# A change to a kernel

A Trainium2 kernel in raw Bass. Each change is traced through the code before it is run; then its result is given, and at the end why.

## The inputs

From the reference program:

~~~python
D_MODEL = 1024
BATCH = 1
SEQ = 1024
DEPTH = 1
D_RNN = 512
N_RNN_BLOCKS = 8
RNN_BLOCK = D_RNN // N_RNN_BLOCKS
CONV_WIDTH = 4
LRU_C = 8.0
N_HEADS = 8
HEAD_DIM = 64
D_ATTN = N_HEADS * HEAD_DIM
N_IDX_HEADS = 8
IDX_DIM = 64
MAX_TOPK = 256
Q_BLOCK = 128
D_MIX = D_RNN + D_ATTN
SPLITS = (D_RNN, D_RNN, D_ATTN, HEAD_DIM, HEAD_DIM, D_ATTN, N_IDX_HEADS * IDX_DIM, IDX_DIM, N_IDX_HEADS)
D_IN = sum(SPLITS)
EPS = 1e-6
kernel_name = "hymba_rglru_dsa_adaln_block"
_drawn_inputs = setup_inputs
def setup_inputs(seed: int = 0) -> dict:
    key = jax.random.key(seed)
    ks = jax.random.split(key, 16)
    f32 = jnp.float32
    x = jax.random.normal(ks[0], (BATCH, SEQ, D_MODEL), f32)
    c = jax.random.normal(ks[1], (BATCH, D_MODEL), f32)
    norm_g = 1.0 + 0.02 * jax.random.normal(ks[2], (DEPTH, D_MODEL), f32)
    ada_w = jax.random.normal(ks[3], (DEPTH, D_MODEL, 3 * D_MODEL), f32) * (0.5 * D_MODEL ** -0.5)
    ada_b = 0.02 * jax.random.normal(ks[4], (DEPTH, 3 * D_MODEL), f32)
    w_in = jax.random.normal(ks[5], (DEPTH, D_MODEL, D_IN), f32) * (D_MODEL ** -0.5)
    conv_w = jax.random.normal(ks[6], (DEPTH, CONV_WIDTH, D_RNN), f32) * (CONV_WIDTH ** -0.5)
    conv_b = 0.02 * jax.random.normal(ks[7], (DEPTH, D_RNN), f32)
    lru_wx = jax.random.normal(ks[8], (DEPTH, N_RNN_BLOCKS, RNN_BLOCK, RNN_BLOCK), f32) * (RNN_BLOCK ** -0.5)
    lru_bx = 0.02 * jax.random.normal(ks[9], (DEPTH, D_RNN), f32)
    lru_wa = jax.random.normal(ks[10], (DEPTH, N_RNN_BLOCKS, RNN_BLOCK, RNN_BLOCK), f32) * (RNN_BLOCK ** -0.5)
    lru_ba = 0.02 * jax.random.normal(ks[11], (DEPTH, D_RNN), f32)
    a_c = jax.random.uniform(ks[12], (DEPTH, D_RNN), f32, 0.9, 0.999)
    a0 = a_c ** (1.0 / LRU_C)
    lru_a = jnp.log(a0) - jnp.log1p(-a0)
    w_out = jax.random.normal(ks[13], (DEPTH, D_MIX, D_MODEL), f32) * (D_MIX ** -0.5)
    final_g = 1.0 + 0.02 * jax.random.normal(ks[14], (D_MODEL,), f32)
    return {"x": x, "c": c, "norm_g": norm_g, "ada_w": ada_w, "ada_b": ada_b, "w_in": w_in,
            "conv_w": conv_w, "conv_b": conv_b, "lru_wx": lru_wx, "lru_bx": lru_bx,
            "lru_wa": lru_wa, "lru_ba": lru_ba, "lru_a": lru_a, "w_out": w_out, "final_g": final_g}
def setup_inputs(seed=0):
    import zlib
    import numpy as np
    out = dict(_drawn_inputs(seed))
    spreads = {}
    factors = {'norm_g': 8.0, 'conv_b': 3.405, 'lru_bx': 39.484, 'lru_ba': 41.867, 'final_g': 8.875}
    for name, (base, spread) in spreads.items():
        noise = np.random.default_rng([zlib.crc32(name.encode()), seed]).standard_normal(out[name].shape)
        drawn = base * np.exp(spread * noise) if base else spread * noise
        out[name] = __import__('jax').numpy.asarray(drawn.astype(out[name].dtype))
    for name, factor in factors.items():
        out[name] = (out[name] * factor).astype(out[name].dtype)
    return out
~~~

## The kernel

This version passes the check below. Parts that the changes do not touch are left out, as marked.

~~~python
from contextlib import ExitStack
import concourse.bass as bass
from concourse import mybir
F32 = mybir.dt.float32
F32R = mybir.dt.float32r
BF16 = mybir.dt.bfloat16
F16 = mybir.dt.float16
I32 = mybir.dt.int32
P = 128
S = 1024
D = 1024
KC = D // P
NT = S // P
HALF = 512
HD = 64
NH = 8
D_RNN = 512
CT = D_RNN // P
CONV = 4
LRU_C = 8.0
TOPK = 256
EPS = 1e-6
BIG = 3.0e38
MOD_GROUPS = [(0, KC // 2), (KC // 2, KC)]
SEARCH_BITS = 31
COL = dict(xr=0, gr=512, q=1024, kv=1536, ga=1664, qi=2176, kiwi=2688)
D_IN = 2760
TILES = [("kiwi", 0, 72)] + [("qi", p, P) for p in range(4)]
for _ct in range(CT):
    TILES += [("xr", _ct, P), ("gr", _ct, P)]
TILES += [("gate", 0, P), ("kv", 0, P)] + [("q", p, P) for p in range(4)] + [("ga", p, P) for p in range(4)]
NJ = len(TILES)
J = {(kind, n): j for j, (kind, n, _) in enumerate(TILES)}
STEPS = {j: 1 if t[0] == "gate" else KC for j, t in enumerate(TILES)}
SLAB = {}
for _j, (_kind, _n, _w) in enumerate(TILES):
    if _kind != "gate":
        SLAB[_j] = len(SLAB)
SLAB_TILE = {w: j for j, w in SLAB.items()}
NW = len(SLAB)
SLAB_BUF = {w: w if w < 4 else (w - 1) % 3 for w in range(NW)}
SLAB_PREV = {w: max([v for v in range(w) if SLAB_BUF[v] == SLAB_BUF[w]], default=None) for w in range(NW)}
FIRST = 3
PROJ_PAIR = {j: j if j < FIRST else (j + 1) % 2 for j in range(NJ)}
PROJ_PREV = {j: max([i for i in range(j) if PROJ_PAIR[i] == PROJ_PAIR[j]], default=None) for j in range(NJ)}
PICK = [7, 6, 5, 4, 3, 2]
ACT_COLS = 3
PAIRS = ((7, 2), (6, 3), (5, 4))
UNITS = [(i, h) for h in range(NH) for a, b in PAIRS for i in (a, b)]
def keys_of(i):
    return (i + 1) * P
SCORE_OFF = {i: sum(keys_of(t) for t in range(2, i)) for i in range(2, NT)}
BIAS_OFF = {i: sum(keys_of(t) for t in range(i)) for i in range(NT)}
RAW_KINDS = ("kiwi", "qi", "kv", "q")
RAW_USE = [j for j, t in enumerate(TILES) if t[0] in RAW_KINDS]
EVAC = {j: n for n, j in enumerate(j for j, t in enumerate(TILES) if t[0] not in ("xr", "gr"))}
QS = [j for j in RAW_USE if TILES[j][0] in ("qi", "q")]
ATT = [1, 0, 4, 7, 6, 5, 3, 2]
LAG_T = 1
LAG_PV = LAG_T + 2
LAG_O = LAG_T + 3
LAG_Y = LAG_T + 10
LAG_OUT = LAG_T + 12
LAST_STEP = 64 + LAG_OUT
MASK_ORDER = (3, 4, 5, 0, 1, 2)
CMP_AT = {0: 4, 1: 5, 2: 0, 3: 1, 4: 2}
TIE_AT = {2: (3, 4), 3: (5,), 4: (0,), 5: (1,), 6: (2,)}
FLIP_AT = {3 + n: c for n, c in enumerate(MASK_ORDER)}
RANK_AT = {4 + n: c for n, c in enumerate(MASK_ORDER)}
BIAS_AT = {5 + n: c for n, c in enumerate(MASK_ORDER)}
WO_START = 10
OUT_START = 20
PIECES = {g: [2 * (g - OUT_START), 2 * (g - OUT_START) + 1] for g in range(OUT_START, 2 * OUT_START - LAG_OUT)}
PIECES.update({g: [g - LAG_OUT] for g in range(2 * OUT_START - LAG_OUT, LAST_STEP)})
PIECES.update({LAST_STEP - 8 + n: [56 + o] for n, o in enumerate((0, 1, 4, 5, 2, 3, 6, 7))})
HEAD_UNITS = 2 * len(PICK)
FIRST_US = dict(PE=32.0, ACT=61.0, DVE=62.0, POOL=44.0, SP=44.0)
FIRST_STEP_US = (3.7, 0.06, 0.7)
EVAC_LAG = 2.5
SPLIT_US = 3.9
COUNT_A_US = (1.38, 1.27, 1.16)
COUNT_US = (0.98, 0.84, 0.71)
OWN_US = 0.45
UPDATE_US = 0.48
UPDATE_LAG = 0.8
TABLE = {"silu": "silu", "sig": "sigmoid", "decay": "sigmoid", "root": "sqrt"}
def stages():
    work = {}
    def add(engine, event, us, rank, *after):
        work[event] = (engine, us, rank, [a if isinstance(a[0], tuple) else (a, 0.1) for a in after])
    raw_use = [j for j, t in enumerate(TILES) if t[0] in RAW_KINDS]
    stacks = [j for j, t in enumerate(TILES) if t[0] in ("qi", "q")]
    for j, (kind, n, _) in enumerate(TILES):
        w = SLAB.get(j)
        for k in range(STEPS[j]):
            need = []
            if k == 0:
                if w is None or w > FIRST:
                    need.append(("split", w) if w is not None else ("gacc", KC - 1))
                if PROJ_PREV[j] is not None:
                    before = TILES[PROJ_PREV[j]][:2]
                    need.append({"xr": ("conv", before[1], 3), "gr": ("silu", before[1]), "qi": ("after", PROJ_PREV[j]), "kiwi": ("after", PROJ_PREV[j])}.get(before[0], ("evac", PROJ_PREV[j])))
            if j or k:
                need.append((("kstep", j, k - 1) if k else ("kstep", j - 1, STEPS[j - 1] - 1), 0.0))
            add("PE", ("kstep", j, k), 1.8 if kind == "gate" else FIRST_STEP_US[j] if j < FIRST else 1.37, 10, *need)
        done = (("kstep", j, STEPS[j] - 1), EVAC_LAG if kind in ("q", "ga") else 0.2)
        rnn_free = [("rnn", c, 4) for c in range(CT) if J["gr", c] < j]
        if kind not in ("xr", "gr"):
            need = [done] + (rnn_free[-1:] if kind in RAW_KINDS else [])
            if kind in RAW_KINDS and raw_use.index(j):
                need.append(("after", raw_use[raw_use.index(j) - 1]))
            if kind == "qi" and stacks.index(j):
                need.append(("stack", stacks[stacks.index(j) - 1]))
            if (kind, n) == ("q", 0):
                need += [("vtr",), ("after", J["gate", 0])]
            if kind == "kv":
# ... lines 117 to 186 left out
    add("POOL", ("bias01",), 1.2, 6, ("sum", last))
    for c in range(len(PICK)):
        add("DVE", ("nonneg", c), 0.3 + keys_of(PICK[c]) / 960, 2, (("causal",), -0.5 * (len(PICK) - 1 - c)), *([(("nonneg", c - 1), 0.0)] if c else []))
    add("DVE", ("prep",), 3.5, 2, ("nonneg", len(PICK) - 1))
    add("ACT", ("sign",), 3.0, 2, (("prep",), -2.5))
    for it in range(SEARCH_BITS):
# ... lines 193 to 222 left out
        start, _, _, event = min(first.values())
        engine, us = work[event][:2]
# ... lines 225 to 237 left out
ORDER = stages()
SLOT, PAIR, BEFORE = {}, {}, {}
# ... lines 240 to 244 left out
XT_BANK = [u % 4 if u < KC else 2 + u % 4 for u in range(2 * KC)]
IDX_SLOTS = max(SLOT["idx", u] for u in range(len(UNITS))) + 1
def pt_ring():
    uses = {}
    for g in range(LAST_STEP + 1):
        if g >= LAG_Y and (g - LAG_Y) % 8 == 0 and (g - LAG_Y) // 8 < NT:
            uses["Y", (g - LAG_Y) // 8, 0] = len(uses)
        if LAG_T <= g < 64 + LAG_T:
            i = ATT[(g - LAG_T) // 8]
            for b in range((keys_of(i) + HALF - 1) // HALF):
                uses["T", g - LAG_T, b] = len(uses)
    return uses
PT_USE = pt_ring()
def use_t(use):
    return sum(what == "T" and u < use for (what, n, b), u in PT_USE.items())
def last_t(g):
    return max(u for (what, n, b), u in PT_USE.items() if what == "T" and n == g)
PT_BY_USE = {u: key for key, u in PT_USE.items()}
def layer_kernel(nc, x, small, ada_w, ada_b, w_tiles, lru_wx, lru_wa, w_out, final_g, out):
    ALU = mybir.AluOpType
    ACT = mybir.ActivationFunctionType
    X = mybir.AxisListType.X
    with ExitStack() as ctx:
        def sem(name):
            return ctx.enter_context(nc.semaphore(name))
# ... lines 270 to 272 left out
        def region(size):
            at = free[0]
            free[0] += size
            assert free[0] <= end, (free[0], end)
            return at
        def sb(name, at, shape, dt=F32):
            t = nc.alloc_sbuf_tensor_at(name, shape, dt, offset=at)
            return t
        R_H = region(65536)
# ... lines 282 to 287 left out
        R_W = region(24576)
# ... lines 289 to 295 left out
        R_Q = region(32768)
        x_sb = sb("x_sb", R_Q, [P, NT, D])
        qs = sb("qs", R_Q, [P, NH, S], F32R)
        w_raw.append(sb("w_raw3", R_Q + 6 * 4096, [P, KC, P]))
        w_lo.append(sb("w_lo3", R_Q + 6 * 4096, [P, KC, P], F32R))
        w_hi.append(sb("w_hi3", R_Q + 7 * 4096, [P, KC, P], F32R))
        R_K = region(8192)
        key_hi = sb("key_hi", R_K, [P, S], F32R)
        key_lo = sb("key_lo", R_K + 4096, [P, S], F32R)
        R_V = region(4096)
        lru_w = sb("lru_w", R_V, [P, 2, CT, P])
        v_pair = sb("v_pair", R_V, [P, NT, P], F32R)
        R_S = region(4 * sum(keys_of(i) for i in range(2, NT)))
# ... lines 309 to 312 left out
        R_B = region(2 * sum(keys_of(i) for i in range(NT)))
# ... lines 314 to 317 left out
        R_R = region(12288)
# ... lines 319 to 335 left out
        R_YR = region(16384)
        R_GA = region(16384)
# ... lines 338 to 342 left out
        R_G = region(4096)
# ... lines 344 to 359 left out
        def tiny(n, dt=F32):
            used[0] += n
            assert used[0] <= 224
            t = tinies[:, used[0] - n:used[0]]
            return t if dt == F32 else t.bitcast(dt)
# ... lines 365 to 388 left out
        pairs = [ctx.enter_context(nc.psum_tensor(f"pair{b}", [P, 2 * HALF], F32)) for b in range(4)]
        psum = [pairs[b // 2][:, (b % 2) * HALF:(b % 2 + 1) * HALF] for b in range(8)]
        proj_ps = ((0, 1), (2, 3), (4, 5))
        flipped = psum[3].bitcast(BF16)
        rank_banks = (psum[5], psum[7])
        own_miss = psum[7][:, 0:len(PICK) - ACT_COLS].bitcast(I32)
        low, carry = (psum[7][:, ACT_COLS * n:ACT_COLS * (n + 1)].bitcast(I32) for n in (2, 3))
        small_in = sem("small_in")
        x_in = [sem(f"x_in{t}") for t in range(NT)]
# ... lines 398 to 464 left out
        rank_ps = sem("rank_ps")
        bias_ok = sem("bias_ok")
        wo_hi_ok = sem("wo_hi_ok")
        yr_hi_ok = sem("yr_hi_ok")
# ... lines 469 to 471 left out
        fg_in = sem("fg_in")
        yr_ok = sem("yr_ok")
        att_ps = sem("att_ps")
# ... lines 475 to 498 left out
        def bank(b, w=HALF):
            return psum[b][:, 0:w]
        def prob_of(g):
            return (prob[0], prob[1], prob_late if g >= 16 else prob_early)[g % 3]
        def out_bank(ti, half):
            return bank(3) if ti < NT - 1 else bank(4 + half)
        def f32(ap):
            return ap.bitcast(F32)
        def slab_use(w):
            return sum(SLAB_BUF[v] == SLAB_BUF[w] for v in range(w + 1))
        block = ctx.enter_context(nc.Block())
        @block.sync
        def _(sp):
            def load_slab(w):
                kind, n, width = TILES[SLAB_TILE[w]]
                c0 = COL[kind] + n * P
                if w == FIRST:
                    sp.wait_ge(xt_ps, 2 * KC)
                if SLAB_PREV[w] is not None:
                    sp.wait_ge(proj_done, SLAB_TILE[SLAB_PREV[w]] + 1)
                src = w_tiles[:, KC * c0:KC * (c0 + width)].rearrange("p (k c) -> p k c", k=KC)
                sp.dma_start(w_raw[SLAB_BUF[w]][:, :, 0:width], src).then_inc(w_in_s[SLAB_BUF[w]], 16)
            sp.dma_start(sm[:, :], small).then_inc(small_in, 16)
            def load_x(t):
                sp.dma_start(x_sb[:, t, :], x[t * P:(t + 1) * P, :]).then_inc(x_in[t], 16)
            def load_ada(k, n):
                src = ada_w[k * P:(k + 1) * P, 0:2 * D].rearrange("p (b m) -> p b m", b=2)
                sp.dma_start(ada[k][n][:, :, :], src[:, :, n * (D // 2):(n + 1) * (D // 2)]).then_inc(ada_in[k][n], 16)
# ... lines 527 to 545 left out
            for o in ORDER["SP"]:
                if o[0] == "load":
                    load_slab(o[1])
                if o[0] == "stack":
# ... lines 550 to 554 left out
                    if kind in ("kiwi", "kv"):
                        s = keyi_dup if kind == "kiwi" else key_dup
                        sp.dma_start(f32(key_hi[64:128, :]), f32(key_hi[0:64, :])).then_inc(s, 16)
                        sp.dma_start(f32(key_lo[64:128, :]), f32(key_lo[0:64, :])).then_inc(s, 16)
                    else:
                        even, odd = 2 * n, 2 * n + 1
                        for dst, src in ((qs[0:64, even, :], half_hi[0:64, :]), (qs[64:128, odd, :], half_hi[64:128, :])):
                            sp.dma_start(f32(dst), f32(src)).then_inc(stacked, 16)
                        if kind == "qi":
                            sp.wait_ge(halves_ok, RAW_USE.index(o[1]) + 1)
                        for dst, src in ((qs[64:128, even, :], half_lo[0:64, :]), (qs[0:64, odd, :], half_lo[64:128, :])):
                            sp.dma_start(f32(dst), f32(src)).then_inc(stacked, 16)
                if o[0] == "adag":
# ... lines 568 to 575 left out
            for m in range(KC):
                sp.dma_start(wo_raw[:, m, :], w_out[m * P:(m + 1) * P, :]).then_inc(wo_in[m], 16)
            sp.wait_ge(bias_ok, len(PICK))
            sp.wait_ge(halves_ok, len(RAW_USE))
            sp.wait_ge(evac_done, len(EVAC))
# ... lines 581 to 599 left out
        def _(pool):
            chained = [0]
            def link(ins):
                chained[0] += 1
                ins.then_inc(pool_c, 1)
                pool.wait_ge(pool_c, chained[0])
# ... lines 606 to 612 left out
            def root(t):
                pool.wait_ge(sq_ok, t + 1)
                link(nc.gpsimd.tensor_scalar(ss[:, t:t + 1], ss[:, t:t + 1], 1.0 / D, EPS, ALU.mult, ALU.add))
                nc.gpsimd.tensor_tensor(rstd[:, t:t + 1], ss[:, t:t + 1], n_half[:, :], ALU.pow).then_inc(rstd_ok, 1)
            def split_slab(w):
                pool.wait_ge(w_in_s[SLAB_BUF[w]], 16 * slab_use(w))
                width = TILES[SLAB_TILE[w]][2]
                if SLAB_PREV[w] is not None:
                    pool.wait_ge(proj_done, SLAB_TILE[SLAB_PREV[w]] + 1)
                src, hi, lo = (t[SLAB_BUF[w]][:, :, 0:width] for t in (w_raw, w_hi, w_lo))
                link(nc.gpsimd.tensor_scalar(hi, src, 1.0, 0.0, ALU.mult, ALU.add))
                nc.gpsimd.tensor_tensor(lo[:, 0:4, :], src[:, 0:4, :], f32(hi)[:, 0:4, :], ALU.subtract)
                nc.gpsimd.tensor_tensor(lo[:, 4:8, :], src[:, 4:8, :], f32(hi)[:, 4:8, :], ALU.subtract).then_inc(w_split, 1)
            def causal(i):
                d = score_sb[:, SCORE_OFF[i] + i * P:SCORE_OFF[i] + keys_of(i)]
                nc.gpsimd.affine_select(out=d, in_=d, compare_op=ALU.is_ge, fill=-BIG, base=0,
                                        pattern=[[-1, P]], channel_multiplier=1).then_inc(masked, 1)
# ... lines 630 to 640 left out
            def after_evac(j):
                kind, n, _ = TILES[j]
                pool.wait_ge(evac_done, EVAC[j] + 1)
                if kind == "kv":
                    pool.wait_ge(slot_done, IDX_SLOTS)
                    nc.gpsimd.tensor_tensor(key_lo[0:64, :], raw[0:64, :], f32(key_hi[0:64, :]), ALU.subtract).then_inc(halves_ok, 1)
                if kind == "q":
                    pool.wait_ge(stacked, 64 * stacks[0])
# ... lines 649 to 694 left out
            def split_yr(ti):
                i = ATT[ti]
                pool.wait_ge(yr_hi_ok, ti + 1)
                t = slice(i * P, (i + 1) * P)
                nc.gpsimd.tensor_tensor(yr_lo[:, :, t], yr[:, :, t], f32(yr_hi[ti % 2][:, :, :]), ALU.subtract).then_inc(yr_ok, 1)
# ... lines 700 to 720 left out
        def _(act):
# ... lines 722 to 725 left out
            def square(t):
                act.wait_ge(x_in[t], 16)
                if t >= 2:
                    act.wait_ge(sq_ok, t - 1)
                nc.scalar.activation((raw, gate_b)[t % 2][:, :], x_sb[:, t, :], ACT.Square, accum_out=ss[:, t:t + 1]).then_inc(sq_ok, 1)
            def copy_xt(u):
                half, k = divmod(u, KC)
                act.wait_ge(xt_ps, u + 1)
                nc.scalar.activation(xt[:, k, half * HALF:(half + 1) * HALF], bank(XT_BANK[u]), ACT.Copy).then_inc(xt_act, 1)
            def modulate(k):
                act.wait_ge(mod_ok, k // (KC // 2) + 1)
                act.wait_ge(xt_act, KC + k + 1)
                shift, scale = mod[:, k:k + 1], mod[:, 8 + k:9 + k]
                nc.scalar.activation(h_hi[:, k, :], xt[:, k, :], ACT.Identity, bias=shift, scale=scale).then_inc(h_hi_ok, 1)
                act.wait_ge(h_hi_ok, k + 1)
                nc.scalar.activation(xt[:, k, :], xt[:, k, :], ACT.Identity, bias=shift, scale=scale).then_inc(h_full, 1)
# ... lines 742 to 753 left out
            def evacuate(j):
# ... lines 755 to 780 left out
                else:
                    if kind == "kiwi":
                        nc.scalar.activation(key_hi[0:64, :], src[0:64, :], ACT.Copy).then_inc(key_hi_ok, 1)
                        ins = nc.scalar.activation(raw[64:width, :], src[64:width, :], ACT.Copy)
                    if kind == "qi":
# ... lines 786 to 789 left out
            def search(it, c):
                if it:
                    act.wait_ge(cand_a, ACT_COLS * (it - 1) + c + 1)
                elif c == 0:
                    act.wait_ge(prep_ok, 1)
                    act.wait_ge(signed, ACT_COLS)
                i = PICK[c]
                nc.scalar.activation(junk[i], score_sb[:, SCORE_OFF[i]:SCORE_OFF[i] + keys_of(i)], ACT.Sign,
                                     bias=cand[:, c:c + 1], scale=-1.0, accum_out=cnt[:, c:c + 1]).then_inc(count_a, 1)
            def compare(c):
                i = PICK[c]
                n = keys_of(i)
                t = bias_sb[:, BIAS_OFF[i]:BIAS_OFF[i] + n]
                nc.scalar.activation(t, score_sb[:, SCORE_OFF[i]:SCORE_OFF[i] + n], ACT.Sign, bias=neg_thr[:, c:c + 1],
                                     scale=sign[:, c:c + 1], accum_out=cnt[:, c:c + 1]).then_inc(compared, 1)
            relus = 0
            for o in ORDER["ACT"]:
                if o[0] == "evac":
                    evacuate(o[1])
                if o[0] == "wi_out":
                    act.wait_ge(wi_ps, 1)
                    nc.scalar.activation(w_idx[:, :], psum[6][:, 0:NT * NH], ACT.Copy, scale=NH ** -0.5).then_inc(wi_ok, 1)
                if o[0] == "relu":
                    i, h = UNITS[o[1]]
# ... lines 814 to 854 left out
                if o[0] == "vcopy":
                    act.wait_ge(v_ps, 1)
                    nc.scalar.activation(v_raw[:, :, :], psum[4][:, :].rearrange("p (c d) -> p c d", d=HD), ACT.Copy)
                    nc.scalar.activation(v_pair[:, :, 0:HD], psum[4][:, :].rearrange("p (c d) -> p c d", d=HD), ACT.Copy).then_inc(v_evac, 1)
                if o[0] == "cmp":
                    nc.scalar.activation(warm[:, :], ones[:, :], ACT.Exp)
                    act.wait_ge(own_thr_ok, 1)
                    compare(o[1])
            def yr_half(ti):
                i = ATT[ti]
                if ti >= 2:
                    act.wait_ge(out_ps, 2 * (ti - 1))
                nc.scalar.activation(yr_hi[ti % 2][:, :, :], yr[:, :, i * P:(i + 1) * P], ACT.Copy).then_inc(yr_hi_ok, 1)
            act.wait_ge(rnn_done, CT)
            for g in range(LAST_STEP + 1):
                if g == OUT_START - 4:
                    act.wait_ge(bias_ok, len(PICK))
                    yr_half(0)
                    yr_half(1)
# ... lines 874 to 877 left out
                if g >= LAG_PV and (g - LAG_PV) % 2 == 0 and (g - LAG_PV) // 2 < 32:
                    q = (g - LAG_PV) // 2
                    act.wait_ge(pv_ps, q + 1)
                    if q >= 2:
                        act.wait_ge(fold_ps, q - 1)
                    nc.scalar.activation(pv_sb[q % 2][:, :, :], psum[2][:, 0:256].rearrange("p (h q) -> p h q", h=2), ACT.Copy).then_inc(pv_ok, 1)
                if LAG_T <= g < 64 + LAG_T:
                    i = ATT[(g - LAG_T) // 8]
# ... lines 886 to 888 left out
                    for b in range((keys_of(i) + HALF - 1) // HALF):
# ... lines 890 to 892 left out
                        nc.scalar.activation(pt_hi[:, 4 * b:4 * b + nc4, hh, :],
                                             psum[use % 2][:, 0:nc4 * P].rearrange("p (c q) -> p c q", q=P), ACT.Copy).then_inc(t_hi, 1)
                if g < 64:
                    i = ATT[g // 8]
# ... lines 897 to 906 left out
                if g in FLIP_AT:
                    k = MASK_ORDER.index(FLIP_AT[g])
                    n = keys_of(PICK[FLIP_AT[g]])
                    act.wait_ge(flip_ps, k + 1)
                    if k >= 2:
# ... lines 912 to 940 left out
        def _(dve):
            chained = [0]
            def link(ins):
                chained[0] += 1
                ins.then_inc(dve_c, 1)
                dve.wait_ge(dve_c, chained[0])
# ... lines 947 to 968 left out
            def normalize(t):
                dve.wait_ge(rstd_ok, t + 1)
                nc.vector.tensor_scalar(x_sb[:, t, :], x_sb[:, t, :], rstd[:, t:t + 1], None, ALU.mult).then_inc(xn_ok, 1)
            def accumulate(k, n):
                g0, g1 = MOD_GROUPS[n]
                v_acc = acc[:, :].rearrange("p (b m) -> p b m", b=2)[:, :, g0 * P:g1 * P]
                dve.wait_ge(ada_in[k][n], 16)
                if k == 0:
                    dve.wait_ge(c_ok, 1)
                    nc.vector.tensor_scalar(v_acc, ada[k][n][:, :, :], c_act[:, k:k + 1], None, ALU.mult).then_inc(acc_ok[n], 1)
                else:
                    dve.wait_ge(acc_ok[n], k)
                    nc.vector.scalar_tensor_tensor(v_acc, ada[k][n][:, :, :], c_act[:, k:k + 1], v_acc, ALU.mult, ALU.add).then_inc(acc_ok[n], 1)
            def modulation(n):
                g0, g1 = MOD_GROUPS[n]
                dve.wait_ge(mod_ps, n + 1)
                v_mod, v_ps, v_b = (t.rearrange("p (b k) -> p b k", b=2)[:, :, g0:g1] for t in (mod[:, :], psum[7 - n][:, 0:16], sm[:, 16:32]))
                link(nc.vector.tensor_tensor(v_mod, v_ps, v_b, ALU.add))
                nc.vector.scalar_tensor_tensor(mod[:, 8 + g0:8 + g1], mod[:, 8 + g0:8 + g1], 1.0, sm[:, 8 + g0:8 + g1], ALU.add, ALU.mult).then_inc(mod_ok, 1)
            def low_half(k):
                dve.wait_ge(h_full, k + 1)
                nc.vector.tensor_tensor(h_lo[:, k, :], xt[:, k, :], f32(h_hi[:, k, :]), ALU.subtract).then_inc(h_lo_ok, 1)
# ... lines 991 to 1007 left out
            def cols(c, t):
                return t[:, c:c + 1]
            def scores(c):
                return score_sb[:, SCORE_OFF[PICK[c]]:SCORE_OFF[PICK[c]] + keys_of(PICK[c])]
            def prepare():
                dve.wait_ge(dve_c, chained[0])
                link(nc.vector.tensor_scalar(pick[:, :], cnt[:, :], 0.0, None, ALU.is_ge))
                nc.vector.tensor_scalar(sign[:, :], pick[:, :], 2.0, -1.0, ALU.mult, ALU.add).then_inc(sign_ok, 1)
                for c in range(len(PICK)):
                    n = keys_of(PICK[c])
                    ins = nc.vector.tensor_scalar(cols(c, nK), cols(c, pick), float(n - 2 * TOPK + 1), -float(n - TOPK + 1), ALU.mult, ALU.add)
                link(ins)
                for c in range(ACT_COLS):
                    nc.vector.tensor_scalar(cols(c, lim), cols(c, nK), 2.0, float(keys_of(PICK[c])), ALU.mult, ALU.add)
                nc.vector.memset(cand[:, :].bitcast(I32), 1 << 30).then_inc(prep_ok, 1)
                dve.wait_ge(sign_ok, 1)
                for c in range(ACT_COLS, len(PICK)):
                    ins = nc.vector.tensor_scalar(scores(c), scores(c), cols(c, sign), None, ALU.mult)
                link(ins)
            def count(c):
                nc.vector.tensor_scalar(junk[PICK[c]], scores(c), cols(c, cand), cols(c, nK), ALU.is_ge, ALU.add,
                                        accum_out=cols(c, cnt)).then_inc(counted, 1)
            own = slice(ACT_COLS, len(PICK))
            icand = cand[:, :].bitcast(I32)
            def bit(it):
                return 1 << (SEARCH_BITS - 1 - it)
            def update(it, c):
                dve.wait_ge(count_a, ACT_COLS * it + c + 1)
                nc.vector.tensor_scalar(cols(c, miss), cols(c, cnt), cols(c, lim), float(bit(it)), ALU.is_gt, ALU.mult).then_inc(miss_a, 1)
                dve.wait_ge(miss_a, ACT_COLS * it + c + 1)
                nc.vector.tensor_scalar(icand[:, c:c + 1], cols(c, miss), bit(it) >> 1, icand[:, c:c + 1],
                                        ALU.bitwise_xor, ALU.bitwise_xor).then_inc(cand_a, 1)
            def narrow_own(it):
                dve.wait_ge(counted, 3 * it + 3)
                nc.vector.tensor_scalar(own_miss, cnt[:, own], 0.0, float(bit(it)), ALU.is_lt, ALU.mult).then_inc(miss_d, 1)
                dve.wait_ge(miss_d, it + 1)
                nc.vector.scalar_tensor_tensor(icand[:, own], own_miss, bit(it) >> 1, icand[:, own],
                                               ALU.bitwise_xor, ALU.bitwise_xor).then_inc(cand_d, 1)
            def own_threshold():
                dve.wait_ge(cand_d, SEARCH_BITS)
                nc.vector.scalar_tensor_tensor(neg_thr[:, own], cand[:, own], -1.0, sign[:, own], ALU.mult, ALU.mult).then_inc(own_thr_ok, 1)
            act_cols = slice(0, ACT_COLS)
            def settle():
                high = poly[:, 0:3].bitcast(I32)
                found = cand[:, act_cols].bitcast(I32)
                dve.wait_ge(cand_a, ACT_COLS * SEARCH_BITS)
                nc.vector.tensor_scalar(low, found, 0xFFFF, None, ALU.bitwise_and)
                link(nc.vector.tensor_scalar(high, found, 16, None, ALU.logical_shift_right))
                link(nc.vector.tensor_scalar(low, low, 1, None, ALU.add))
                link(nc.vector.tensor_scalar(carry, low, 16, None, ALU.logical_shift_right))
                nc.vector.tensor_scalar(low, low, 0xFFFF, None, ALU.bitwise_and)
                link(nc.vector.tensor_tensor(high, high, carry, ALU.add))
                link(nc.vector.tensor_scalar(high, high, 16, None, ALU.logical_shift_left))
                link(nc.vector.tensor_tensor(thr[:, act_cols].bitcast(I32), high, low, ALU.bitwise_or))
            def settle_counts():
                for c in range(ACT_COLS):
                    ins = nc.vector.tensor_scalar(junk[PICK[c]], scores(c), cols(c, thr), cols(c, nK),
                                                  ALU.is_ge, ALU.add, accum_out=cols(c, cnt))
                link(ins)
                link(nc.vector.scalar_tensor_tensor(thr[:, act_cols], cnt[:, act_cols], 0.0, thr[:, act_cols], ALU.is_ge, ALU.mult))
                nc.vector.tensor_tensor(cand[:, act_cols], thr[:, act_cols], cand[:, act_cols], ALU.max).then_inc(thr_ok, 1)
                dve.wait_ge(thr_ok, 1)
                nc.vector.scalar_tensor_tensor(neg_thr[:, act_cols], cand[:, act_cols], -1.0, sign[:, act_cols], ALU.mult, ALU.mult).then_inc(thr_ok, 1)
            def ties(c):
                i = PICK[c]
                n = keys_of(i)
                dve.wait_ge(compared, MASK_ORDER.index(c) + 1)
                nc.vector.tensor_scalar(cols(c, nK), cols(c, cnt), -0.5, -0.5 * (n - 2 * TOPK), ALU.mult, ALU.add).then_inc(dve_c, 1)
                chained[0] += 1
                nc.vector.tensor_scalar(tie[i][:, :], bias_sb[:, BIAS_OFF[i]:BIAS_OFF[i] + n], 0.0, None, ALU.is_equal).then_inc(tie_ok, 1)
            def biases(c):
                i = PICK[c]
                n = keys_of(i)
                k = MASK_ORDER.index(c)
# ... lines 1082 to 1089 left out
                link(ins)
                nc.vector.tensor_scalar(bias_sb[:, BIAS_OFF[i]:BIAS_OFF[i] + n], tie[i][:, :], BIG, None, ALU.mult).then_inc(bias_ok, 1)
            sums = 0
            for o in ORDER["DVE"]:
                if o[0] == "after" and o[1] == 0:
                    dve.wait_ge(key_hi_ok, 1)
                    nc.vector.tensor_tensor(key_lo[0:64, :], pairs[PROJ_PAIR[0]][0:64, :], f32(key_hi[0:64, :]), ALU.subtract).then_inc(halves_ok, 1)
                if o[0] == "after" and o[1] > 0:
                    dve.wait_ge(evac_done, EVAC[o[1]] + 1)
# ... lines 1099 to 1121 left out
                if o[0] == "nonneg":
                    c = o[1]
                    dve.wait_ge(masked, c + 1)
                    dve.wait_ge(dve_c, chained[0])
                    nc.vector.tensor_scalar(junk[PICK[c]], scores(c), 0.0, -float(TOPK), ALU.is_ge, ALU.add,
                                            accum_out=cols(c, cnt)).then_inc(dve_c, 1)
                    chained[0] += 1
# ... lines 1129 to 1140 left out
                if o[0] == "sum":
# ... lines 1142 to 1151 left out
                    else:
                        dve.wait_ge(summed, sums - len(PICK) + 1)
                        nc.vector.scalar_tensor_tensor(dst, src, w, dst, ALU.mult, ALU.add).then_inc(summed, 1)
                    sums += 1
# ... lines 1156 to 1174 left out
            for g in range(LAST_STEP + 1):
                if g < 64:
                    i = ATT[g // 8]
                    n = keys_of(i)
                    if g == 16:
                        dve.wait_ge(bias_ok, len(PICK))
                    dve.wait_ge(att_ps, g + 1)
                    if g >= 3:
# ... lines 1183 to 1211 left out
                if g >= LAG_Y and (g - LAG_Y) % 8 == 0 and (g - LAG_Y) // 8 < NT:
# ... lines 1213 to 1219 left out
                    if ti == 1:
                        dve.wait_ge(bias_ok, len(PICK))
                    nc.vector.tensor_tensor(ya_raw[ti % 2][:, :, :], psum[use % 2][:, :].rearrange("p (c q) -> p c q", q=P),
                                            ga[:, :, i * P:(i + 1) * P], ALU.mult).then_inc(ya_mul, 1)
                    dve.wait_ge(ya_hi_ok, ti + 1)
                    nc.vector.tensor_tensor(ya_lo[ti % 2][:, :, :], ya_raw[ti % 2][:, :, :], f32(ya_hi[ti % 2][:, :, :]), ALU.subtract).then_inc(ya_ok, 1)
                if LAG_T <= g < 64 + LAG_T:
                    i = ATT[(g - LAG_T) // 8]
                    hh = (g - LAG_T) % 2
                    for b in range((keys_of(i) + HALF - 1) // HALF):
                        use = PT_USE["T", g - LAG_T, b]
                        nc4 = min(4, i + 1 - 4 * b)
                        dve.wait_ge(t_hi, use_t(use) + 1)
                        nc.vector.tensor_tensor(pt_lo[:, 4 * b:4 * b + nc4, hh, :], psum[use % 2][:, 0:nc4 * P].rearrange("p (c q) -> p c q", q=P),
                                                f32(pt_hi[:, 4 * b:4 * b + nc4, hh, :]), ALU.subtract).then_inc(t_lo, 1)
                if g >= LAG_O and (g - LAG_O) % 2 == 0 and (g - LAG_O) // 2 < 32:
# ... lines 1236 to 1246 left out
                    nc.vector.tensor_tensor(o_sb[:, pr * P:(pr + 1) * P].rearrange("p (h d) -> p h d", h=2),
                                            psum[2][:, c0:c0 + P].rearrange("p (h d) -> p h d", h=2),
                                            rinv[:, :].unsqueeze(2).to_broadcast([P, 2, HD]), ALU.mult).then_inc(o_ok, 1)
            dve.wait_ge(rstd1_ok, NT)
            dve.wait_ge(fg_in, 16)
            for half in range(2):
                t = slice(half * HALF, (half + 1) * HALF)
                xs = x_res[(NT - 1) % 2][:, t].rearrange("p (c q) -> p c q", q=P)
                nc.vector.scalar_tensor_tensor(xs, xs, ssq[:, 3:4], fg_bc[:, 4 * half:4 * half + 4, :], ALU.mult, ALU.mult).then_inc(last_ok, 1)
        @block.tensor
        def _(pe):
            pe.wait_ge(ident_ok, 1)
            def transpose_x(u):
                half, k = divmod(u, KC)
                pe.wait_ge(xn_ok, 4 * (half + 1))
                if half:
                    pe.wait_ge(xt_act, max(KC, u - 3))
                elif u >= 4:
                    pe.wait_ge(xt_act, u - 3)
                for t in range(4):
                    ins = nc.tensor.transpose(psum[XT_BANK[u]][:, t * P:(t + 1) * P], x_sb[:, 4 * half + t, k * P:(k + 1) * P], ident[:, :])
                ins.then_inc(xt_ps, 1)
            def mod_sums(g):
                g0, g1 = MOD_GROUPS[g]
                pe.wait_ge(acc_ok[g], KC)
                for n in [*range(g0, g1), *range(KC + g0, KC + g1)]:
                    ins = nc.tensor.matmul(psum[7 - g][:, n:n + 1], acc[:, n * P:(n + 1) * P], ones[:, :], start=True, stop=True)
                ins.then_inc(mod_ps, 1)
            def first_part(j, k, low):
# ... lines 1276 to 1283 left out
                for p, (w, hh) in enumerate([(w_high, h_lo)] if low else [(w_high, h_hi), (w_low, h_hi)]):
                    for half in range(2):
                        ins = nc.tensor.matmul(psum[proj_ps[PROJ_PAIR[j]][half]][0:width, :], w[:, k, 0:width], hh[:, k, half * HALF:(half + 1) * HALF],
                                               start=(k == 0 and p == 0 and low == 0), stop=(k == KC - 1 and low == 1))
                if k == KC - 1 and low:
                    ins.then_inc(proj_done, 1)
            def kstep(j, k):
# ... lines 1291 to 1306 left out
                if kind == "gate":
                    for half in range(2):
                        ins = nc.tensor.matmul(bank(banks[half]), ones[:, :].to_broadcast([P, P]), gate_acc[:, half * HALF:(half + 1) * HALF],
                                               start=True, stop=True)
                else:
                    b = SLAB_BUF[SLAB[j]]
                    for p, (w, hh) in enumerate(((w_hi, h_hi), (w_hi, h_lo), (w_lo, h_hi))):
                        for half in range(2):
                            ins = nc.tensor.matmul(psum[banks[half]][0:width, :], w[b][:, k, 0:width], hh[:, k, half * HALF:(half + 1) * HALF],
                                                   start=(k == 0 and p == 0), stop=(k == KC - 1 and p == 2))
                if k == STEPS[j] - 1:
                    ins.then_inc(proj_done, 1)
            def first_two(k):
                for low in range(2):
                    for j in range(2):
                        first_part(j, k, low)
            def third(k):
                for low in range(2):
                    first_part(2, k, low)
# ... lines 1326 to 1344 left out
            for k in range(KC // 2, KC):
                third(k)
                if k == KC // 2 + 1:
                    pe.wait_ge(evac_done, 1)
                    for t in range(NT):
                        ins = nc.tensor.transpose(psum[6][:, t * NH:(t + 1) * NH], raw[64:72, t * P:(t + 1) * P], ident[64:72, 64:72])
                    ins.then_inc(wi_ps, 1)
            for o in ORDER["PE"]:
                if o[0] == "kstep" and o[1] >= FIRST:
                    kstep(o[1], o[2])
                if o[0] == "vtr":
                    pe.wait_ge(evac_done, EVAC[J["kv", 0]] + 1)
                    pe.wait_ge(slot_free, len(SLOT))
                    for t in range(NT):
                        ins = nc.tensor.transpose(psum[4][:, t * HD:(t + 1) * HD], raw[64:128, t * P:(t + 1) * P], ident[64:128, 64:128])
                    ins.then_inc(v_ps, 1)
                if o[0] == "idx":
# ... lines 1362 to 1373 left out
                    for c in range(0, n, HALF):
                        w = min(HALF, n - c)
                        dst = psum[2 * PAIR[o] + c // HALF][:, 0:w]
                        nc.tensor.matmul(dst, qs[:, h, i * P:(i + 1) * P], key_hi[:, c:c + w], start=True, stop=False)
                        ins = nc.tensor.matmul(dst, qs[:, h, i * P:(i + 1) * P], key_lo[:, c:c + w], start=False, stop=True)
                    ins.then_inc(slot_done, 1)
                if o[0] == "gates":
# ... lines 1381 to 1384 left out
                    for c in range(2):
                        ins = nc.tensor.matmul(bank(2 * PAIR[o] + c), lru_w[:, g, ct, :], rnn["xc"][:, c * HALF:(c + 1) * HALF], start=True, stop=True)
                    ins.then_inc(slot_done, 1)
            def wait_pt_free(use):
                what, n, _ = PT_BY_USE[use - 2]
                if what == "T":
                    pe.wait_ge(t_lo, use_t(use - 2) + 1)
                else:
                    pe.wait_ge(ya_mul, n + 1)
# ... lines 1394 to 1396 left out
            for g in range(LAST_STEP + 1):
                if g < 64:
# ... lines 1399 to 1404 left out
                    if g == 16:
                        pe.wait_ge(bias_ok, len(PICK))
                    for c in range(0, n, HALF):
                        w = min(HALF, n - c)
                        dst = psum[4 + 2 * (g % 2) + c // HALF][:, 0:w]
                        nc.tensor.matmul(dst, qs[:, h, i * P:(i + 1) * P], key_hi[:, c:c + w], start=True, stop=False)
                        ins = nc.tensor.matmul(dst, qs[:, h, i * P:(i + 1) * P], key_lo[:, c:c + w], start=False, stop=True)
                    ins.then_inc(att_ps, 1)
                if g in FLIP_AT:
                    k = MASK_ORDER.index(FLIP_AT[g])
                    i = PICK[FLIP_AT[g]]
                    if k == 0:
                        pe.wait_ge(tri_ok, 1)
# ... lines 1418 to 1421 left out
                    for c in range(i + 1):
                        ins = nc.tensor.transpose(flipped[:, c * P:(c + 1) * P], tie[i][:, c * P:(c + 1) * P], ident_b[:, :])
                    ins.then_inc(flip_ps, 1)
                for o in PIECES.get(g, ()):
                    ti, piece = divmod(o, 8)
                    i = ATT[ti]
                    half = piece // 4
                    if piece % 4 == 0:
                        if ti == NT - 1:
                            pe.wait_ge(att_min, 64)
                        elif 2 * ti + half:
                            pe.wait_ge(y_ok, 2 * ti + half)
                    if ti == 0 and piece < 4:
                        pe.wait_ge(wo_ok, 2 * piece + 2)
                    if piece == 0:
                        pe.wait_ge(yr_ok, ti + 1)
                    if piece == 2:
                        pe.wait_ge(ya_ok, ti + 1)
                    for m in (2 * (piece % 4), 2 * (piece % 4) + 1):
                        if m < CT:
                            y2 = (yr_hi[ti % 2][:, m, :], yr_lo[:, m, i * P:(i + 1) * P])
                        else:
                            y2 = (ya_hi[ti % 2][:, m - CT, :], ya_lo[ti % 2][:, m - CT, :])
                        for p, (y, w) in enumerate(((y2[0], wo_hi), (y2[0], wo_lo), (y2[1], wo_hi))):
                            ins = nc.tensor.matmul(out_bank(ti, half), y, w[:, m, half * HALF:(half + 1) * HALF],
                                                   start=(m == 0 and p == 0), stop=(m == KC - 1 and p == 2))
                    if piece % 4 == 3:
                        ins.then_inc(out_ps, 1)
                if g >= LAG_Y and (g - LAG_Y) % 8 == 0 and (g - LAG_Y) // 8 < NT:
                    ti = (g - LAG_Y) // 8
                    use = PT_USE["Y", ti, 0]
                    pe.wait_ge(o_ok, 4 * ti + 4)
                    wait_pt_free(use)
                    for m in range(4):
                        ins = nc.tensor.transpose(psum[use % 2][:, m * P:(m + 1) * P], o_sb[:, m * P:(m + 1) * P], ident[:, :])
                    ins.then_inc(t_ps, 1)
                if g >= LAG_PV and (g - LAG_PV) % 2 == 0 and (g - LAG_PV) // 2 < 32:
                    q = (g - LAG_PV) // 2
                    i = ATT[q // 4]
                    last_use = last_t(2 * q + 1)
                    pe.wait_ge(t_lo, use_t(last_use) + 1)
                    if q:
                        pe.wait_ge(pv_ok, q)
                        pe.wait_ge(o_ok, q)
                    for c in range(i + 1):
                        for p, t in enumerate((pt_hi, pt_lo)):
                            ins = nc.tensor.matmul(psum[2][:, 0:256], v_pair[:, c, :], t[:, c, :, :].rearrange("p h q -> p (h q)"),
                                                   start=(c == 0 and p == 0), stop=(c == i and p == 1))
                    ins.then_inc(pv_ps, 1)
                if LAG_T <= g < 64 + LAG_T:
                    i = ATT[(g - LAG_T) // 8]
                    if g == LAG_T:
                        pe.wait_ge(evac_done, len(EVAC))
                    pe.wait_ge(exp_ok, g - LAG_T + 1)
                    for b in range((keys_of(i) + HALF - 1) // HALF):
                        use = PT_USE["T", g - LAG_T, b]
                        if use >= 2:
                            wait_pt_free(use)
                        for c in range(4 * b, min(4 * b + 4, i + 1)):
                            ins = nc.tensor.transpose(psum[use % 2][:, (c % 4) * P:(c % 4 + 1) * P], prob_of(g - LAG_T)[:, c * P:(c + 1) * P], ident[:, :])
                        ins.then_inc(t_ps, 1)
                if g >= LAG_O and (g - LAG_O) % 2 == 0 and (g - LAG_O) // 2 < 32:
                    q = (g - LAG_O) // 2
                    pe.wait_ge(pv_ok, q + 1)
                    if q >= 2:
                        pe.wait_ge(o_ok, q - 1)
                    for hh in range(2):
                        c0 = 256 + 128 * (q % 2) + HD * hh
                        ins = nc.tensor.matmul(psum[2][:, c0:c0 + HD], pv_sb[q % 2][:, hh, :], fold[:, :], start=True, stop=True)
                    ins.then_inc(fold_ps, 1)
                if g in RANK_AT:
                    k = MASK_ORDER.index(RANK_AT[g])
                    i = PICK[RANK_AT[g]]
                    n = keys_of(i)
                    pe.wait_ge(flip_ok, k + 1)
                    if k == 0:
                        pe.wait_ge(thr_ok, 2)
                    else:
                        pe.wait_ge(bias_ok, k)
                    for b in range(0, n, HALF):
                        w = min(HALF, n - b)
                        last = (b + w) // P - 1
                        for c in range(last + 1):
                            at = max(c * P - b, 0)
                            ins = nc.tensor.matmul(rank_banks[b // HALF][:, at:w], tie_t[k % 2][:, c * P:(c + 1) * P],
                                                   tri[:, b + at - c * P:b + w - c * P], start=(c == 0), stop=(c == last))
                    ins.then_inc(rank_ps, 1)
def kernel(**inputs):
    import numpy as np
    import concourse.bacc as bacc
    from concourse.bass_utils import run_bass_kernel_spmd
    a = {k: np.asarray(v) for k, v in inputs.items()}
    def cols(v):
        return v.reshape(-1, P).T
    w3 = a["w_in"][0].reshape(KC, P, D_IN).transpose(1, 0, 2)
# ... lines 1517 to 1528 left out
    args = [nc.dram_tensor(f"in_{k}", v.shape, mybir.dt.from_np(v.dtype), kind="ExternalInput").ap() for k, v in arrays.items()]
    out = nc.dram_tensor("out", (S, D), F32, kind="ExternalOutput").ap()
# ... lines 1531 to 1534 left out
~~~

## The check

Each version is built for the chip and then run in the instruction-level simulator with its race detector on. The run must end, and the outputs must be finite and agree with the reference within bounds. A version can fail by a data race, a semaphore race, a deadlock, NaN or inf, wrong values, a read of memory that it has not written, or a refusal by the build. The simulator fills memory that was never written with NaN and refuses most reads of bytes that still belong to an earlier tile.

## Change 1, to the kernel above

~~~diff
--- before.py
+++ after.py
@@ -68,6 +68,8 @@
 FLIP_AT = {3 + n: c for n, c in enumerate(MASK_ORDER)}
 RANK_AT = {4 + n: c for n, c in enumerate(MASK_ORDER)}
 BIAS_AT = {5 + n: c for n, c in enumerate(MASK_ORDER)}
+WARM_AT = range(10, 16)
+WARM_MATMULS = 3
 WO_START = 10
 OUT_START = 20
 PIECES = {g: [2 * (g - OUT_START), 2 * (g - OUT_START) + 1] for g in range(OUT_START, 2 * OUT_START - LAG_OUT)}
@@ -1468,6 +1470,10 @@
                             ins = nc.tensor.matmul(psum[2][:, 0:256], v_pair[:, c, :], t[:, c, :, :].rearrange("p h q -> p (h q)"),
                                                    start=(c == 0 and p == 0), stop=(c == i and p == 1))
                     ins.then_inc(pv_ps, 1)
+                if g in WARM_AT:
+                    pe.wait_ge(bias_ok, len(PICK))
+                    for _ in range(WARM_MATMULS):
+                        nc.tensor.matmul(psum[7][:, :], key_lo[:, 0:P], key_hi[:, 0:HALF], start=True, stop=True)
                 if LAG_T <= g < 64 + LAG_T:
                     i = ATT[(g - LAG_T) // 8]
                     if g == LAG_T:
~~~

### Trace

1. Hunk 1 adds `WARM_AT = range(10, 16)` and `WARM_MATMULS = 3`. Hunk 2 adds to the PE loop, after the PV block and before the `LAG_T` block, a wait `bias_ok >= 6` and three matmuls into all 512 columns of `psum[7]`, reading `key_lo[:, 0:128]` and `key_hi[:, 0:512]`. No semaphore is incremented. The steps touched are g = 10..15, 18 matmuls in all.

2. Legality. Both operands are F32R in SBUF over 128 partitions, the pairing of dtypes that `qs` and `key_hi` already form. K=128, M=128, N=512. The output is 512 fp32 = 2048 bytes, one PSUM bank, which the Trainium skill's PSUM page gives as the limit per matmul. It is legal.

3. Who writes the operands first? `key_hi[0:64]` and `key_lo[0:64]` are written over all S columns. The shown `key_lo` subtraction and both DMA duplicates, `key_hi[64:128, :]` and `key_lo[64:128, :]`, also cover all columns. At g=0 the score matmuls read 256 columns of these tensors over all 128 partitions. The waits in front of them are left out, but each producer is one whole-tensor instruction, so ordering columns 0:256 orders 256:512 too. The only declarations shown in `R_K` are these two, and the score matmuls keep reading them to g=63. Nothing shown rewrites them; this closes.

4. Does any score use bank 7 during 10..15? ATT begins 1, 0, 4. For g=0..7 n=256; for g=8..15 n=128; both use only `c//HALF` = 0, hence banks 4 and 6. At g=16, i=4, n=640, banks 4 and 5. At g=17 banks 6 and 7: this is the first score in bank 7. It comes two steps after the last warm matmul, on the same engine. The skill states matmuls start and complete in program order, and the score begins with `start=True`, so warm results are overwritten. DVE reads it only after `att_ps >= 18`, carried by a later score matmul.

5. Other tenants of bank 7. `own_miss`, `low` and `carry` serve the search and `settle`, whose writes come before `thr_ok`; PE waits `thr_ok, 2` before the first rank matmul. Rank uses `rank_banks[1] = psum[7]` at g=4..9 for n > 512. The last mask is c=2, n=768, so bank 7 really is in use at g=9. Is its reader finished? The psum reads inside `biases` are partly left out, but `link(ins)` awaits them before the final instruction, which reads `tie` and increments `bias_ok`. That count reaching 6 covers all six masks. The score at g=17 rests on the same `bias_ok` count, `if g == 16: pe.wait_ge(bias_ok, ...)`. The final `out_bank` use, bank 4+half, belongs to ti=7 after `att_min >= 64`. PT uses banks 0 and 1, PV bank 2, out pieces bank 3. No collision remains.

6. Can the earlier wait deadlock? The sixth `biases` has BIAS_AT g=10. PE at g=10 has issued score 10 (`att_ps` = 11) before the wait; rank 6 was issued at the end of g=9. After the wait come T for g-1=9 and fold q=3. Does DVE need either before its g=10 `biases`? The call is not printed. In the DVE loop the shown blocks after the gap 1183 to 1211 are Y, T and O, and the loop ends after O. A call inside the O block's gap would have to break the block that `o_sb` closes. So the call falls in 1183 to 1211, ahead of T's `t_hi` wait.

7. What DVE needs to reach it: `att_ps >= 11`, issued; T and O of g=9 and below. T at DVE g=9 needs PE's transposes at g=9, issued. O at g=8, q=2, needs fold at PE g=8, issued. The prob buffer has three slots, so its previous user is g=7, whose transposes PE issues at g=8. ACT likewise reaches its flips by g=8, and compares by g=5, before any PE work past the wait. Thus DVE can reach `biases`, increment to 6, and release PE. At g=11..15 the wait is already met.

8. Semaphores. `bias_ok` is only raised, by DVE, and the same threshold is waited on elsewhere; a repeated wait adds no ambiguity. The warm outputs are read by nobody, so no value changes; finite keys give finite sums.

9. Forecast: the riskiest new access is the first bank-7 write at g=10 after the rank reader, closed by `bias_ok >= 6` behind `link(ins)`. The remaining doubt is the unprinted place of the `biases` call. The expectation is that it passes.

Verdict before the run: it passes the check (chance of passing: 91 in 100).

### Result

The version passed the check. It also gave the right result on a Trainium2 chip.

## Why change 1 passed

A near version failed with a data race:

~~~text
RaceCondition: Single-core race (core 0)
READ(qs_85) without proper synchronization with prior op WRITE(q_free_141) that updates fg_in to 16, but this READ only waited on fg_in >= 0. The prior op is SDMA packets on HWDGE queue of SP (qSPDynamicHW) engines 0,1,2,3,4,5,6,7,8,9,10,11,12,13,14,15 (#106 on engine 0).
Prior Instruction I-304 :  SP DMACopy wait:S[att_ps]>=16 out=[dt.float32@q_free_141_set:[[8192, 128], [1024, 8], [1, 128]]] in=[dt.float32@in_final_g_set:[[0, 128], [128, 8], [1, 128]]] queue=qSPDynamicHW mode=Copy oob_is_err=True cce_op=AluOpType.bypass single_packet=False ant_dge_precooked=True  update:S[fg_in]+=16
[cut]
~~~

From that version to this one:

~~~diff
--- before.py
+++ after.py
@@ -1474,5 +1474,5 @@
                     pe.wait_ge(bias_ok, len(PICK))
                     for _ in range(WARM_MATMULS):
-                        nc.tensor.matmul(psum[7][:, :], qs[:, 0, 0:P], key_hi[:, 0:HALF], start=True, stop=True)
+                        nc.tensor.matmul(psum[7][:, :], key_lo[:, 0:P], key_hi[:, 0:HALF], start=True, stop=True)
                 if LAG_T <= g < 64 + LAG_T:
                     i = ATT[(g - LAG_T) // 8]
~~~

Two things could race: the new writes to bank 7 and the new operand reads. The bank is safe because `pe.wait_ge(bias_ok, len(PICK))` stands before the matmuls, and each `bias_ok` increment follows `link(ins)` in `biases`; the later scores overwrite the bank with `start=True`.

The operand is where the near version failed. It read `qs[:, 0, 0:P]`, the first 512 bytes of `R_Q` in each partition. The message names a write of `final_g` into `q_free_141`, in each of 128 partitions 8 runs of 128 elements, 1024 elements apart (128 query columns of each head in `qs`), issued by SP after `att_ps >= 16`, racing with a read of `qs`. So SP reuses part of the `qs` memory once 16 scores are done. By ATT, those are the scores of blocks 1 and 0, the last that read query columns 0:256. The warm matmuls at g = 10..15 follow scores 11 to 16 in PE order, so the increment to 16 comes from the score at g=15, ahead of that step's warm reads, and SP may write while they read.

Here the operand is `key_lo[:, 0:P]`. `R_K` is a separate region, and the scores read `key_hi` and `key_lo` to g=63, so freeing query columns does not touch them. The rule comes from the code; the message shows its breach.

The trace in hindsight. The forecast was right. Steps 3 and 5 decided it: the operands lie in `R_K`, still read by later scores, and bank 7 is released by `bias_ok`. Step 5 says "PT uses banks 0 and 1, PV bank 2, out pieces bank 3" and holds for the steps in question. Step 4's "the first score in bank 7" at g=17 is right: n=640 needs `c//HALF` = 1 at odd g. Steps 6 and 7 rested on an unprinted `biases` call and ACT lines; the pass settles the deadlock doubt. Step 3 rested on left-out waits before the first scores, and the pass settles that in the simulator and, for the result, on a chip. The trace did not discuss SP's reuse of `qs`, which this version does not read in the new lines.

To carry over. When adding dummy matmuls that borrow existing tiles, check each operand's memory for a later overwrite released by a count, such as `att_ps`, that the added reads do not hold back; choose operands that later real work still reads.
